# A change to a kernel

A Trainium2 kernel in raw Bass. Each change is traced through the code before it is run; then its result is given, and at the end why.

## The inputs

From the reference program:

~~~python
D_MODEL = 1024
BATCH = 1
SEQ = 1024
DEPTH = 1
GRID_W = 64
CTX_LEN = 256
D_MIX = D_MODEL
D_ATTN = D_MIX // 2
D_POOL = D_MIX - D_ATTN
MLA_HEADS = 4
QK_NOPE_DIM = 128
QK_ROPE_DIM = 64
QK_HEAD_DIM = QK_NOPE_DIM + QK_ROPE_DIM
V_HEAD_DIM = D_ATTN // MLA_HEADS
Q_LORA_RANK = 256
KV_LORA_RANK = 128
ROPE_AXIS_DIM = QK_ROPE_DIM // 2
ROPE_BASE = 10000.0
POOL_WINDOWS = (2, 4, 8, 16)
POOL_GROUPS = len(POOL_WINDOWS)
POOL_GROUP_DIM = D_POOL // POOL_GROUPS
Q_BLOCK = 128
NORM_EPS = 1e-6
OFF_CQ = 0
OFF_CKV = OFF_CQ + Q_LORA_RANK
OFF_KR = OFF_CKV + KV_LORA_RANK
OFF_GA = OFF_KR + QK_ROPE_DIM
OFF_PIN = OFF_GA + D_ATTN
OFF_GP = OFF_PIN + D_POOL
D_IN_PROJ = OFF_GP + D_POOL
DEPTH_2 = 2
N_EVEN = (DEPTH_2 + 1) // 2
N_ODD = DEPTH_2 // 2
CHUNK = 64
EPS = 1e-6
RET_HEADS = 4
RET_DV = D_MODEL // 2 // RET_HEADS
RET_DK = RET_DV
GLA_HEADS = 4
GLA_DV = D_MODEL // 2 // GLA_HEADS
GLA_DK = GLA_DV // 2
GLA_RANK = 16
GLA_TAU = 16.0
AB_IN = sum(AB_SIZES)
HGRN_DK = 128
def setup_inputs(seed=0):
    out = dict(first_inputs(seed))
    for name, value in second_inputs(seed + 1).items():
        if name != "x":
            out[name + "_2"] = value
    return out
def setup_inputs(seed=0):
    import zlib
    import numpy as np
    out = dict(_drawn_inputs(seed))
    spreads = {}
    factors = {'ctx': 6.634,
     'c_ctx': 3.5,
     'b_mod': 3.04,
     'q_lora_g': 8.0,
     'kv_lora_g': 6.098,
     'q_norm_g': 8.0,
     'k_norm_g': 8.0,
     'pool_scale': 2.733,
     'norm_mix_g_2': 2.807,
     'norm_ffn_g_2': 7.829,
     'final_norm_g_2': 8.098,
     'gla_b_a2_2': 3.723,
     'ret_norm_g_2': 21.721,
     'gla_norm_g_2': 8.0,
     'hgrn_lb_logits_2': 7.348,
     'hgrn_norm_g_2': 24.822}
    for name, (base, spread) in spreads.items():
        noise = np.random.default_rng([zlib.crc32(name.encode()), seed]).standard_normal(out[name].shape)
        drawn = base * np.exp(spread * noise) if base else spread * noise
        out[name] = __import__('jax').numpy.asarray(drawn.astype(out[name].dtype))
    for name, factor in factors.items():
        out[name] = (out[name] * factor).astype(out[name].dtype)
    return out
~~~

## The kernel

This version passes the check below. Parts that the changes do not touch are left out, as marked.

~~~python
import math
from contextlib import ExitStack, contextmanager
import numpy as np
import concourse.bass as bass
from concourse import mybir
P = 128
F32 = mybir.dt.float32
I32 = mybir.dt.int32
U32 = mybir.dt.uint32
ALU = mybir.AluOpType
ACT = mybir.ActivationFunctionType
AX = mybir.AxisListType
ds = bass.ds
D = 1024
T = 1024
CTX = 256
NT = T // P
NC_T = CTX // P
KD = D // P
HEADS = 4
NOPE, ROPE = 128, 64
QK = NOPE + ROPE
LORA_Q, LORA_KV = 256, 128
LR = LORA_Q + LORA_KV + ROPE
# ... lines 25 to 28 left out
FF_T = D_FF // P
# ... lines 30 to 36 left out
LEVELS = (64, 32, 16, 8, 4, 2, 1)
# ... lines 38 to 43 left out
def shape_constants():
# ... lines 45 to 63 left out
    right = [np.concatenate([np.arange(b + s, b + 2 * s) for b in range(0, P, 2 * s)]) for s in LEVELS]
# ... lines 65 to 68 left out
def stage(nc, name, *sems):
    handles = [nc.alloc_semaphore(f"{name}_{s}") for s in sems]
    with nc.Block() as block:
        yield (block, *handles)
    nc.clear_and_free_semaphores(handles)
    nc.all_engine_barrier()
# ... lines 75 to 77 left out
    def at(self, off, *shape):
        n = math.prod(shape)
        ap = self.t[:, off:off + n]
        if len(shape) == 2:
            return ap.rearrange("p (a b) -> p a b", a=shape[0])
        if len(shape) == 3:
            return ap.rearrange("p (a b c) -> p a b c", a=shape[0], b=shape[1])
        return ap
# ... lines 86 to 148 left out
def project(nc, g, name, K, groups, w_src, nb, wbufs, evac, early=(), then=None, early_sem=0):
    early_by = [(b + early_sem, g.n_early[b + early_sem]) for b in early]
    G = len(groups)
# ... lines 152 to 221 left out
def blocks_of(w, c0, width):
    v = w.rearrange("(k p) n -> p k n", p=P)
    return lambda n: v[:, :, ds(c0 + n * width, width)] if not isinstance(n, int) else v[:, :, c0 + n * width:c0 + (n + 1) * width]
def front_stage(nc, g, I):
    A = g.arena
# ... lines 227 to 230 left out
    w0, w1, w_lr = A.at(8192, KD, 512), A.at(12288, KD, 512), A.at(12288, KD, LR)
# ... lines 232 to 238 left out
    wq, wkv = A.at(39872, 2, HEADS * QK), A.at(41408, HEADS * 256)
# ... lines 240 to 245 left out
    W = T + PAD
    pt, s2, s4, inv = A.at(12288, 4, W), A.at(43584, W), A.at(44624, W), A.at(45664, T)
# ... lines 248 to 263 left out
        before = [min(FILL, n + n // 2) for n in (i, i + 1)]
# ... lines 265 to 269 left out
    with stage(nc, "front", *names) as (block, cvec, rest, x0, x1, x2, x3, x4, x5, x6, x7, x8, x9, m0, m1, m2, m3, m4, m5, m6, m7, m_gate, w_l, w_ga, w_gp, w_pin,
# ... lines 271 to 273 left out
        x_in, m_in, br_out = (x0, x1, x2, x3, x4, x5, x6, x7, x8, x9), (m0, m1, m2, m3, m4, m5, m6, m7), (br0, br1)
# ... lines 275 to 468 left out
        def _(dve):
# ... lines 470 to 552 left out
            def heads(t):
                both = (0, 1) if t < NT else (1,)
# ... lines 555 to 616 left out
        def _(act):
# ... lines 618 to 634 left out
            def take_low_rank(t):
                act.wait_ge(lr_mm, t + 1)
                bank = g.ps[:, 6 + t % 2, :]
# ... lines 638 to 690 left out
def attention_stage(nc, g, I):
    A = g.arena
# ... lines 693 to 698 left out
    ht = A.at(16384, KD, T)
# ... lines 700 to 966 left out
def project_one_reader(nc, g, name, K, groups, w_src, nb, wbufs, evac, early=(), write_after=None):
    G, NB = len(groups), 8
# ... lines 969 to 1014 left out
def ffn_stage(nc, g, I, xt):
    A = g.arena
    w_gate, w_up, w_down = (I[n].rearrange("a k n -> (a k) n") for n in ("ffn_w_gate_2", "ffn_w_up_2", "ffn_w_down_2"))
    wg, wu = blocks_of(w_gate, 0, P), blocks_of(w_up, 0, P)
    w_next = blocks_of(I["c_w_in_2"].rearrange("a k n -> (a k) n"), D, 512)
    buf = [w.rearrange("p k n -> p (k n)")[:, 0:KD * 2 * P].rearrange("p (k n) -> p k n", k=KD) for w in g.w]
    h, tmp, ht = A.at(24576, FF_T, T), A.at(47104, 4, 512), A.at(16384, KD, T)
# ... lines 1022 to 1024 left out
    K = FF_T // 2
    down_rows = w_down.rearrange("(k p) n -> p k n", p=P)
    PIECES = ((0, 4), (4, 8), (8, K))
    low = [A.at(10240, 4, 512), A.at(14336, 4, 512), A.at(8192, K - 8, 512)]
    high, spare = A.at(16384, K, 512), A.at(12288, 4, 512)
# ... lines 1030 to 1057 left out
    with stage(nc, "ffn", *names) as (block, w0, w1, mm, silu, hidden, b11, b21, b22, b12, b21_again, piece, piece_used, combined, summed, dn_done, xadded, root, xs_made, n_tr, n_taken):
# ... lines 1059 to 1178 left out
        def _(dve):
# ... lines 1180 to 1185 left out
            LEFT = {2: ((2, 1), (2, 2), ALU.add), 6: ((2, 1), (1, 1), ALU.subtract), 5: ((1, 1), (1, 2), ALU.add), 1: ((1, 1), (2, 2), ALU.add), 7: ((1, 2), (2, 2), ALU.subtract)}
            def sum_tokens(n, parts=((0, 8), (8, K))):
# ... lines 1188 to 1190 left out
                for k0, k1 in parts:
                    one, two, op = LEFT[m]
# ... lines 1193 to 1288 left out
def mixer_zero_stage(nc, g, I):
    A = g.arena
    w = I["ab_w_in_2"].rearrange("a k n -> (a k) n")
    w_ab = I["ab_w_out_2"].rearrange("a k n -> (a k) n")
    F, H, L, HALF = 2, HEADS, NLEV - 1, P // 2
# ... lines 1294 to 1297 left out
    ht = g.ht
    wb, wg, wo = [A.at(8192, KD, 512), A.at(12288, KD, 512)], [A.at(24576, KD, 512), A.at(28672, KD, 512)], [A.at(12288, KD, 512), A.at(8192, KD, 512)]
    QT, KT, KK, AV, BQ, BK, BV, LA = 0, 512, 1024, 1536, 2048, 2304, 2560, 3072
    z = g.z_dram
    by_chunk = z.rearrange("c p w -> p c w")
# ... lines 1303 to 1308 left out
    m1, m2 = A.at(48640, 512), A.at(41216, 512)
# ... lines 1310 to 1318 left out
    gate = [A.at(47104 + 1024 * b, D) for b in range(2)]
# ... lines 1320 to 1325 left out
    early = list(g.n_early)
# ... lines 1327 to 1354 left out
    with stage(nc, "m0", *names) as (block, consts, pos_in, w0, w1, wg0, wg1, wo0, wo1, mm, v_taken, ba_taken, b_taken, zed, ln_made, la_made,
# ... lines 1356 to 1360 left out
        w_in, wg_in, wo_in, z_in = (w0, w1), (wg0, wg1), (wo0, wo1), (z_in0, z_in1)
        v_out, b_out, la_out, q_out, t_out, k_out = (vout0, vout1), (bout0, bout1), (laout0, laout1), (qout0, qout1), (tout0, tout1), (kout0, kout1, kout2)
# ... lines 1363 to 1637 left out
        def _(dve):
# ... lines 1639 to 1695 left out
            def mid(c, s):
                left, _ = halves(G[c % 2], s)
                return left[:, :, :, s - 1:s].broadcast_to([P, F, P // (2 * s), s])
            def differences(c, m):
# ... lines 1700 to 1702 left out
                left, right = halves(e[lev % 2], s)
                V.tensor_tensor(left, mid(c, s), halves(G[c % 2], s)[0], ALU.subtract)
                V.tensor_tensor(right, halves(G[c % 2], s)[1], mid(c, s), ALU.subtract).then_inc(diff, 1)
            def queries(c, m):
                lev, s = level(c, m), LEVELS[m - 1]
                left, right = halves(e[lev % 2], s)
# ... lines 1709 to 1732 left out
            def decays(c):
                dve.wait_ge(z_in[c % 2], 16 * (c // 2 + 1))
                for f in range(F):
                    last = V.tensor_tensor_scan(G[c % 2][:, f, :], g.ones, part(c, LA, F, P)[:, f, :], 0.0, ALU.mult, ALU.add)
                last.then_inc(g_made, 1)
                dve.drain()
                if c:
                    dve.wait_ge(trk, c)
                V.tensor_tensor(ek, G[c % 2][:, :, P - 1:P].broadcast_to([P, F, P]), G[c % 2], ALU.subtract).then_inc(ekd, 1)
# ... lines 1742 to 1788 left out
            def take_x(t):
                dve.wait_ge(n1t, t + 1)
                V.tensor_tensor(ht[:, :, t * P:(t + 1) * P], g.ps[:, x_bank(t):x_bank(t) + 2, :].rearrange("p a (k t) -> p (a k) t", t=P), g.ffn_g[:, 0:8].unsqueeze(2).broadcast_to([P, KD, P]), ALU.mult).then_inc(ht_taken, 1)
# ... lines 1792 to 1798 left out
            for b in range(2):
                dve.wait_ge(v_out[b], 16 * 8)
                dve.wait_ge(t_out[b], 16 * 4)
            for c in range(NT + 2):
# ... lines 1803 to 1830 left out
                if c + 1 < NT:
                    decays(c + 1)
# ... lines 1833 to 1852 left out
        def _(act):
            def take_value(i):
                p = i if i < 8 else BVAL + i - 8
                act.wait_ge(mm, p + 1)
                if i >= 2:
                    act.wait_ge(v_out[i % 2], 16 * (i // 2))
                nc.scalar.activation(vs[i % 2], g.ps[:, p % 6, :], ACT.Copy).then_inc(v_taken, 1)
            def take_turned(s):
                act.wait_ge(turned, s + 1)
                if s < 8:
                    if s >= 2:
                        act.wait_ge(q_out[s % 2], 16 * (s // 2))
                    nc.scalar.activation(qts[s % 2], g.ps[:, 6 + s % 2, :], ACT.Copy).then_inc(tr_taken, 1)
                else:
                    if s >= 10:
                        act.wait_ge(t_out[s % 2], 16 * ((s - 8) // 2))
                    for h in range(H):
                        last = nc.scalar.activation(kts[s % 2][:, h * P:(h + 1) * P], g.ps[:, 6 + s % 2, h * P:(h + 1) * P], ACT.Copy, scale=1.0 / CHUNK_DECAY[h])
                    last.then_inc(tr_taken, 1)
            for i in range(8):
                take_value(i)
            for h in range(2):
                act.wait_ge(mm, BA + h + 1)
                nc.scalar.activation(bat[0:16, h * 512:(h + 1) * 512], g.ps[0:16, (BA + h) % 6, :], ACT.Copy).then_inc(ba_taken, 1)
            for i in range(8):
# ... lines 1878 to 1880 left out
                nc.scalar.activation(bqs[i % 2], g.ps[:, (BQK + i) % 6, :], ACT.Copy, scale=64 ** -0.5 if i < 4 else 1.0).then_inc(b_taken, 1)
# ... lines 1882 to 1885 left out
            for i in range(4):
# ... lines 1887 to 1889 left out
                nc.scalar.activation(ua[i % 2], ya[i % 2], ACT.Abs)
# ... lines 1891 to 1893 left out
                nc.scalar.activation(ua[i % 2], ua[i % 2], ACT.Ln, bias=1.0).then_inc(ln_made, 1)
            for s in range(16):
                take_turned(s)
                if s >= 14:
                    take_value(8 + s - 14)
# ... lines 1899 to 1920 left out
            for i in range(10, 16):
                take_value(i)
# ... lines 1923 to 1926 left out
            for b in range(3):
                act.wait_ge(k_out[b], 16 * key_stores(13 + (b + 2) % 3))
            for b in range(2):
                act.wait_ge(q_out[b], 16 * 4)
                act.wait_ge(t_out[b], 16 * 4)
            for c in range(NT + 2):
# ... lines 1933 to 1939 left out
                if before:
                    nc.scalar.activation(sq, ss, ACT.Sqrt, scale=1.0 / P, bias=g.eps[:, 0:1]).then_inc(root, 1)
                if last_but:
                    nc.scalar.activation(sq1, ss1, ACT.Sqrt, scale=1.0 / D, bias=g.eps[:, 0:1]).then_inc(root1, 1)
                if now:
# ... lines 1945 to 1948 left out
                    nc.scalar.activation(kd, g.ps[:, 2 * (turn_of(c, 3) % 2), 0:256].rearrange("p (f n) -> p f n", n=P), ACT.Copy).then_inc(kd_made, 1)
                    exps(c, 3)
                if before:
# ... lines 1952 to 1954 left out
                    nc.scalar.activation(ot[:, 0:4, :], g.ps[:, 4, :].rearrange("p (f n) -> p f n", n=P), ACT.Copy, scale=norm_r)
                    nc.scalar.activation(ot[:, 4:8, :], g.ps[:, 5, :].rearrange("p (f n) -> p f n", n=P), ACT.Copy, scale=norm_g).then_inc(ot_ready, 1)
                if now:
                    exps(c, 4)
                    exps(c, 5)
                    for n in range(2):
# ... lines 1961 to 1963 left out
                        nc.scalar.activation(gate[c % 2][:, n * 512:(n + 1) * 512], g.ps[:, 6 + n, :], ACT.Silu).then_inc(gate_made, 1)
# ... lines 1965 to 1971 left out
def layer_zero(nc, g, I):
    A = g.arena
    w_gate, w_up = I["ffn_w_gate_2"].rearrange("a k n -> (a k) n"), I["ffn_w_up_2"].rearrange("a k n -> (a k) n")
    g.first_up = [A.at(28672 + 2048 * b, KD, 2 * P) for b in range(2)]
    g.next_weights = lambda b, i: (g.first_up[b][:, :, i * P:(i + 1) * P], blocks_of((w_gate, w_up)[i], 0, P)(b))
# ... lines 1977 to 1979 left out
    ffn_stage(nc, g, I, g.ht)
    for b in range(2):
        g.n_early[b] += 16
def project_scalar(nc, g, name, K, groups, w_src, wbuf, evac, early=None):
    early_by = g.n_early[early] if early is not None else 0
    with stage(nc, name, "w", "mm", "ev") as (block, landed, mm, ev):
        @block.sync
        def _(sp):
            if early is None:
                sp.dma_start(wbuf, w_src(0)).then_inc(landed, 16)
        @block.tensor
        def _(pe):
            if early is None:
                pe.wait_ge(landed, 16)
            else:
                pe.wait_ge(g.early[early], early_by)
# ... lines 1996 to 2012 left out
def mixer_one_stage(nc, g, I):
    A = g.arena
    w = I["c_w_in_2"].rearrange("a k n -> (a k) n")
    w_c = I["c_w_out_2"].rearrange("a k n -> (a k) n")
# ... lines 2017 to 2027 stand in the diff
    lf, lk = A.at(47104, D), A.at(48128, F, P)
    x = [A.at(24576 + 1024 * b, D) for b in range(2)]
    G, Gk, eq, kc = ([A.at(26624 + 2048 * i + 1024 * b, F, P) for b in range(2)] for i in range(4))
    ek, kd = A.at(34816, F, P), A.at(35840, F, P)
# ... lines 2032 to 2036 left out
    gate = [A.at(18432 + 1024 * b, D) for b in range(2)]
# ... lines 2038 to 2045 left out
    cdiff = g.small.at(88, 8)
    by_chunk = "c p f t -> p c f t"
    x_out = g.moved[0]
    early = list(g.n_early)
    def halves(t, s):
        y = t.rearrange("p f (b u s) -> p f b u s", u=2, s=s)
        return y[:, :, :, 0, :], y[:, :, :, 1, :]
    def level(c, m):
        return L * c + m - 1
    def score_of(lev):
# ... lines 2056 to 2077 stand in the diff
            sp.dma_start(norm_col, I["hgrn_norm_g_2"].rearrange("a (p n) -> (a p) n", n=1)).then_inc(const_in, 16)
            sp.dma_start(wr, I["moe_router_2"].rearrange("a (k p) e -> p (a k) e", p=P)).then_inc(const_in, 16)
            for c in range(NT):
# ... lines 2081 to 2123 stand in the diff
                sp.dma_start(v[c], g.v_dram[c * P:(c + 1) * P, :]).then_inc(v_in[c], 16)
            for c in range(NT + 2):
                if c + 1 < NT:
                    sp.wait_ge(gk_made, c + 1)
                    sp.wait_ge(kc_made, c + 1)
                    sp.dma_start(lf, g.lf_dram[c + 1].rearrange("p f t -> p (f t)")).then_inc(lf_in, 16)
                    sp.dma_start(lk, g.lk_dram[c + 1]).then_inc(lk_in, 16)
                t = c - 2
                if t >= 0:
                    sp.wait_ge(xadded, 2 * t + 2)
                    sp.dma_start(g.x_dram[t * P:(t + 1) * P, :], x[t % 2]).then_inc(x_stored[t % 2], 16)
                    sp.wait_ge(xs_made, t + 1)
                    sp.dma_start(g.h_dram[t * P:(t + 1) * P, :], xs).then_inc(xs_st, 16)
                    if c < NT:
                        sp.wait_ge(n3t, t + 1)
                        sp.wait_ge(x_stored[t % 2], 16 * (t // 2 + 1))
                        sp.dma_start(x[c % 2], g.x_dram[c * P:(c + 1) * P, :]).then_inc(x_in[c % 2], 16)
                if c + 2 < NT:
                    sp.wait_ge(gg_done, 2 * c + 2)
                    sp.dma_start(hc[c % 2], g.ht_dram[c + 2]).then_inc(h_in[c % 2], 16)
                    sp.wait_ge(o_done, c + 1)
                    sp.dma_start(q[c % 2], g.q_dram[c + 2]).then_inc(q_in[c % 2], 16)
                    sp.dma_start(v[c % 2], g.v_dram[(c + 2) * P:(c + 3) * P, :]).then_inc(v_in[c % 2], 16)
# ... lines 2147 to 2150 left out
        def _(pe):
            def scores(c, i):
# ... lines 2153 to 2155 left out
                if i < 2:
                    pe.wait_ge(kc_made, c + 1)
                    pe.wait_ge(q_in[c % 2], 16 * (c // 2 + 1))
# ... lines 2159 to 2179 left out
            def gates(c, i):
                n, k0 = i // 2, i % 2 * 4
                if k0 == 0:
                    pe.wait_ge(h_in[c % 2], 16 * (c // 2 + 1))
                    pe.wait_ge(wg_in[n], 16)
                    if c >= 2:
                        pe.wait_ge(xadded, 2 * (c - 2) + n + 1)
                for k in range(k0, k0 + 4):
                    last = nc.tensor.matmul(g.ps[:, 6 + n, :], hc[c % 2][:, k, :], wg[n][:, k, :], start=(k == 0), stop=(k == KD - 1))
                if k0:
                    last.then_inc(gg_done, 1)
            def outputs(t, i):
                n, k0 = i // 2, i % 2 * 4
                if k0 == 0:
                    pe.wait_ge(ot_ready, t + 1)
                    pe.wait_ge(wc_in[n], 16)
# ... lines 2196 to 2199 left out
                for k in range(k0, k0 + 4):
                    last = nc.tensor.matmul(g.ps[:, 6 + n, :], ot[:, k, :], wc[n][:, k, :], start=(k == 0), stop=(k == KD - 1))
# ... lines 2202 to 2227 left out
            def out(c):
# ... lines 2229 to 2231 left out
                elif c == 1:
# ... lines 2233 to 2237 left out
                    to = g.ps[:, 4 + h // 4, (h % 4) * P:(h % 4 + 1) * P]
                    last = nc.tensor.matmul(to, st[:, h, :], v[c % 2][:, h * P:(h + 1) * P], start=True, stop=(c == 0))
                    if c:
                        last = nc.tensor.matmul(to, eq[c % 2][:, h, :], state[(c - 1) % 2][:, h, :], start=False, stop=True)
# ... lines 2242 to 2263 stand in the diff
                now, before, last_but = c < NT, 1 <= c <= NT, c >= 2
                if now:
                    scores(c, 0)
                    scores(c, 1)
# ... lines 2268 to 2310 left out
        def _(dve):
            V = nc.vector
            def mid(t, c, s):
                left, _ = halves(t, s)
                return left[:, :, :, s - 1:s].broadcast_to([P, F, P // (2 * s), s])
            def differences(c, m):
# ... lines 2317 to 2321 left out
                V.tensor_tensor(er[lev % 2].rearrange("p f (b s) -> p f b s", s=s), halves(G[c % 2], s)[1], mid(G[c % 2], c, s), ALU.subtract).then_inc(diff, 1)
            def queries(c, m):
                lev, s = level(c, m), LEVELS[m - 1]
                dve.wait_ge(ex, lev + 1)
                if m == 1:
                    dve.wait_ge(q_in[c % 2], 16 * (c // 2 + 1))
# ... lines 2328 to 2341 left out
            def decays(c):
                dve.wait_ge(lf_in, 16 * (c + 1))
                for f in range(F):
                    last = V.tensor_tensor_scan(G[c % 2][:, f, :], g.ones, lf[:, f * P:(f + 1) * P], 0.0, ALU.mult, ALU.add)
                last.then_inc(g_made, 1)
                dve.drain()
                dve.wait_ge(lk_in, 16 * (c + 1))
                V.tensor_tensor(Gk[c % 2], lk, G[c % 2], ALU.subtract).then_inc(gk_made, 1)
                dve.drain()
            def last_decays(c):
                if c:
                    dve.wait_ge(trk, c)
                V.tensor_tensor(ek, Gk[c % 2], G[c % 2][:, :, P - 1:P].broadcast_to([P, F, P]), ALU.add).then_inc(ekd, 1)
            def state_queries(c):
                dve.wait_ge(e1, c + 1)
                dve.wait_ge(q_in[c % 2], 16 * (c // 2 + 1))
# ... lines 2358 to 2369 left out
            def normed(t):
# ... lines 2371 to 2373 left out
                for a in range(2):
                    half = slice(a * 512, (a + 1) * 512)
                    dve.wait_ge(squared, 2 * t + a + 1)
                    V.tensor_tensor(og[:, half], g.ps[:, 4 + a, :], gate[t % 2][:, half], ALU.mult)
# ... lines 2378 to 2382 left out
            def residual(t, n):
                dve.wait_ge(co_done, 2 * t + n + 1)
                dve.wait_ge(x_in[t % 2], 16 * (t // 2 + 1))
# ... lines 2386 to 2393 left out
            def take_logits(t):
                dve.wait_ge(lg_done, t + 1)
                V.tensor_scalar(g.lg[:, t, :], g.ps[:, logit_bank(t), 0:NE], rs3, None, ALU.mult).then_inc(lg_taken, 1)
                dve.drain()
# ... lines 2398 to 2403 stand in the diff
            dve.drain()
            V.tensor_scalar(g.ln_lb, lm, -1.0, None, ALU.mult)
            V.tensor_tensor(g.ln_1lb, la, lm, ALU.subtract)
            dve.drain()
# ... lines 2408 to 2441 stand in the diff
                take_value(i)
            dve.wait_ge(k_out, 16 * F)
            dve.wait_ge(f_out, 16 * F)
            V.memset(st, 0.0)
# ... lines 2446 to 2452 stand in the diff
                if now:
                    queries(c, 1)
                if last_but:
                    residual(c - 2, 1)
# ... lines 2457 to 2479 left out
                if c + 1 < NT:
                    decays(c + 1)
# ... lines 2482 to 2485 left out
                if c + 1 < NT:
                    last_decays(c + 1)
# ... lines 2488 to 2504 left out
        def _(act):
            def exps(c, m):
                lev, s = level(c, m), LEVELS[m - 1]
                act.wait_ge(diff, lev + 1)
                left = halves(kl[lev % 2], s)[0]
                nc.scalar.activation(left, left, ACT.Exp)
# ... lines 2511 to 2538 left out
            def root_x():
                nc.scalar.activation(sq3, ss3, ACT.Sqrt, scale=1.0 / D, bias=g.eps[:, 0:1]).then_inc(root3, 1)
            def take_x(t, half=None):
                if half is None:
                    act.wait_ge(n3t, t + 1)
                    nc.scalar.activation(ht3, g.ps[:, x_bank(t):x_bank(t) + 2, :].rearrange("p a (f n) -> p (a f) n", n=P), ACT.Copy).then_inc(ht3_ready, 1)
                else:
                    act.wait_ge(n3t, t + half + 1)
                    act.wait_ge(lg_done, t)
                    nc.scalar.activation(ht3[:, 4 * half:4 * half + 4, :], g.ps[:, x_bank(t) + half, :].rearrange("p (f n) -> p f n", n=P), ACT.Copy).then_inc(ht3_ready, 1)
            act.wait_ge(bound, 1)
            nc.scalar.activation(lb_, la, ACT.Abs)
            act.drain()
            nc.scalar.activation(lb_, lb_, ACT.Exp, scale=-1.0)
# ... lines 2553 to 2586 stand in the diff
                if c == NT:
                    squares_x(c - 2)
                    act.drain()
                    root_x()
# ... lines 2591 to 2594 left out
                if before:
                    act.drain()
                    nc.scalar.activation(sq, ss, ACT.Sqrt, scale=1.0 / P, bias=g.eps_q[:, 0:1]).then_inc(root, 1)
# ... lines 2598 to 2601 left out
                if now:
# ... lines 2603 to 2606 left out
                    nc.scalar.activation(kd, g.ps[:, 2:4, :].rearrange("p a (f n) -> p (a f) n", n=P), ACT.Copy).then_inc(kd_made, 1)
                    exps(c, 3)
                if before:
# ... lines 2610 to 2612 left out
                    nc.scalar.activation(ot, g.ps[:, 4:6, :].rearrange("p a (f n) -> p (a f) n", n=P), ACT.Copy, scale=norm_col).then_inc(ot_ready, 1)
# ... lines 2614 to 2623 left out
                if now:
                    exps(c, 5)
                    for n in range(2):
# ... lines 2627 to 2629 left out
                        nc.scalar.activation(gate[c % 2][:, n * 512:(n + 1) * 512], g.ps[:, 6 + n, :], ACT.Silu).then_inc(gate_made, 1)
# ... lines 2631 to 2640 left out
def layer_one_mixer(nc, g, I):
    A = g.arena
    g.x, g.ht = A.at(0, NT, D), A.at(16384, KD, T)
# ... lines 2644 to 2647 left out
def router(nc, g, S, sems):
# ... lines 2649 to 2655 left out
    posf, col, block, w12 = S.at(720, C), S.at(736, C), S.at(752, C), S.at(768, NT, 2)
# ... lines 2657 to 2664 left out
    def on_gpsimd(pool):
        nc.gpsimd.iota(iota8, [[1, NE]], base=0, channel_multiplier=0, allow_small_or_imprecise_dtypes=True)
        pool.drain().then_inc(iotas, 1)
        nc.gpsimd.tensor_tensor(exclusive, g.tri, g.ones, ALU.subtract)
# ... lines 2669 to 2695 left out
    def on_vector(dve):
# ... lines 2697 to 2704 left out
        v.tensor_tensor(w12[:, :, 0], g.top[:, :, 1], g.top[:, :, 0], ALU.subtract).then_inc(exped, 1)
# ... lines 2706 to 2710 left out
        step(v.tensor_scalar(cc[:, NE:Q], cnt, float(UNIT), 0.0, ALU.subtract, ALU.max))
# ... lines 2712 to 2718 left out
        step(v.tensor_tensor(base, rank, second, ALU.subtract))
        step(v.tensor_reduce(place, ahead, AX.X, ALU.add))
        step(v.tensor_tensor(more, place[:, NE:Q], place[:, 0:NE], ALU.subtract))
# ... lines 2722 to 2731 left out
        step(v.tensor_scalar(block, block, MAGIC, None, ALU.subtract))
# ... lines 2733 to 2751 left out
def expert_stage(nc, g, I, A, x, grow, out):
# ... lines 2753 to 2771 left out
    sems = (*ROUTE, "xg0", "xg1", "xg2", "xg3", "u0", "u1", "d0", "d1", "xt_tr", "xt", "up", "sg", "hid", "dn", "yt", "yt_tr", "yg", "yout", "zero",
            "places", "begin", "x_home", "ye0", "ye1", "ye2", "ye3", "added", "all_out", *(f"late{t}" for t in range(NT)), "sum", "root", "ready", "out")
    with stage(nc, "moe", *sems) as (block, *handles):
        route, (xg0, xg1, xg2, xg3, u0, u1, d0, d1, x_turned, xt_ready, up_done, silu, hidden, dn_done, yt_ready, y_turned, yg_ready, y_out, zeroed, places, begin, x_home, ye0, ye1, ye2, ye3, added, all_out, l0, l1, l2, l3, l4, l5, l6, l7, summed, root, ready, stored) = handles[:len(ROUTE)], handles[len(ROUTE):]
# ... lines 2776 to 2845 left out
        def _(dve):
# ... lines 2847 to 2890 left out
            def early(i):
# ... lines 2892 to 3035 left out
    A = g.arena
# ... lines 3037 to 3041 left out
    A = g.arena
# ... lines 3043 to 3046 left out
    g.x, g.ht = A.at(0, NT, D), A.at(16384, KD, T)
# ... lines 3048 to 3055 left out
def program(nc, I, out):
    with ExitStack() as cx:
# ... lines 3058 to 3063 left out
        g.ps = psum
# ... lines 3065 to 3081 left out
        g.early, g.n_early = [nc.alloc_semaphore(f"early{b}") for b in range(2)], [0, 0]
# ... lines 3083 to 3085 left out
        g.ln_lb, g.ln_1lb = sb("ln_lb", KD)[:, :], sb("ln_1lb", KD)[:, :]
# ... lines 3087 to 3094 left out
        g.x_dram = nc.dram_tensor("x_dram", (T, D), F32).ap()
        g.ht_dram, g.lf_dram, g.lk_dram, g.q_dram = (nc.dram_tensor(f"{n}_dram", (NT, P, KD, P), F32).ap() for n in ("ht", "lf", "lk", "q"))
        g.v_dram = nc.dram_tensor("v_dram", (T, D), F32).ap()
# ... lines 3098 to 3109 left out
    arrays, I = {}, {}
# ... lines 3111 to 3113 left out
        I[name] = nc.dram_tensor(f"in_{name}", a.shape, mybir.dt.from_np(a.dtype), kind="ExternalInput").ap()
# ... lines 3115 to 3117 left out
~~~

## The check

Each version is built for the chip and then run in the instruction-level simulator with its race detector on. The run must end, and the outputs must be finite and agree with the reference within bounds. A version can fail by a data race, a semaphore race, a deadlock, NaN or inf, wrong values, a read of memory that it has not written, or a refusal by the build. The simulator fills memory that was never written with NaN and refuses most reads of bytes that still belong to an earlier tile.

## Change 1, to the kernel above

~~~diff
--- before.py
+++ after.py
@@ -2017,11 +2017,16 @@
     F, H, L, HALF = KD, KD, NLEV - 1, P // 2
     S = L + 2
     ht, wb = A.at(16384, KD, T), [A.at(8192, KD, 512), A.at(12288, KD, 512)]
-    wg = [A.at(0, KD, 512), A.at(4096, KD, 512)]
-    wc = wb
+    wv = [A.at(0, KD, 512), A.at(4096, KD, 512)]
+    wg, wc = wb, wv
+    GROUPS = F
+    s1, s2, s3, s4 = (A.at(40960 + 2048 * i, 4, 512) for i in range(4))
+    a11, a12, a21, a22 = ht[:, 0:4, 0:512], ht[:, 4:8, 0:512], ht[:, 0:4, 512:T], ht[:, 4:8, 512:T]
+    both = [[A.at(24576 + 2048 * b + 1024 * a, T) for a in range(2)] for b in range(2)]
+    p1 = A.at(28672, 512)
+    t1, t2, t4 = (A.at(29184 + 512 * i, 4, P) for i in range(3))
     u1, y0, u2, lfo, lko = (A.at(35840 + 1024 * i, T) for i in range(5))
-    qo = [A.at(24576 + 512 * i, 512) for i in range(4)]
-    vo = [A.at(27648, 512), A.at(28160, 512), A.at(29696, 512), A.at(30208, 512)]
+    vo = [A.at(31744, 512), A.at(32256, 512), A.at(33792, 512), A.at(34304, 512)]
     q = [A.at(40960 + 1024 * b, F, P) for b in range(2)]
     v = [A.at(43008 + 1024 * b, D) for b in range(2)]
     hc = [A.at(45056 + 1024 * b, KD, P) for b in range(2)]
@@ -2056,22 +2061,27 @@
         return S * (lev // L) + lev % L + 2
     def x_bank(t):
         return 4 if t < NT - 2 else 2
+    def gate_of(n):
+        return wb[0][:, :, n % 4 * P:(n % 4 + 1) * P]
+    def rise_of(n):
+        return wb[1][:, :, n % 4 * P:(n % 4 + 1) * P]
+    def feature(m):
+        return m // 2 + 4 * (m % 2)
     def logit_bank(t):
         return 4 if t < NT - 2 else 0
-    names = ("const_in", "ht_out", "wg0", "wg1", "w0", "w1", "wc0", "wc1", "mm", "bound", "bounds", "ln1", "y_made", "f_taken", "ln2", "lf_made",
-             "k_out", "f_out", "q_taken", "qout0", "qout1", "qout2", "qout3", "v_taken", "vout0", "vout1", "vout2", "vout3",
+    names = ("const_in", "ht_out", "wg0", "wg1", "w0", "w1", "wc0", "wc1", "wq0", "wq1", "wq2", "wq3", "s_made", "t_made", "pm", "p1_made", "taken", "mm", "bound", "bounds", "ln1", "y_made", "f_taken", "ln2", "lf_made",
+             "k_out", "f_out", "q_taken", "qout0", "qout1", "v_taken", "vout0", "vout1", "vout2", "vout3",
              "lf_in", "lk_in", "q_in0", "q_in1", "v_in0", "v_in1", "h_in0", "h_in1", "x_in0", "x_in1", "zeroed",
              "g_made", "gk_made", "e1", "kc_made", "ekd", "ek_made", "eq_made", "sc", "picked", "diff", "ex", "ql_made", "trk", "kd_made", "kdv", "updated",
              "o_done", "squared", "root", "og_made", "ot_tr", "ot_ready", "gg_done", "gate_made", "co_done", "xadded", "root3", "xs_made", "n3t", "ht3_ready", "lg_done", "lg_taken", "x_st0", "x_st1", "xs_st", "wr_made")
-    with stage(nc, "m1", *names) as (block, const_in, ht_out, wg0, wg1, w0, w1, wc0, wc1, mm, bound, bounds, ln1, y_made, f_taken, ln2, lf_made,
-                                     k_out, f_out, q_taken, qout0, qout1, qout2, qout3, v_taken, vout0, vout1, vout2, vout3,
+    with stage(nc, "m1", *names) as (block, const_in, ht_out, wg0, wg1, w0, w1, wc0, wc1, wq0, wq1, wq2, wq3, s_made, t_made, pm, p1_made, taken, mm, bound, bounds, ln1, y_made, f_taken, ln2, lf_made,
+                                     k_out, f_out, q_taken, qout0, qout1, v_taken, vout0, vout1, vout2, vout3,
                                      lf_in, lk_in, q_in0, q_in1, v_in0, v_in1, h_in0, h_in1, x_in0, x_in1, zeroed,
                                      g_made, gk_made, e1, kc_made, ekd, ek_made, eq_made, sc, picked, diff, ex, ql_made, trk, kd_made, kdv, updated,
                                      o_done, squared, root, og_made, ot_tr, ot_ready, gg_done, gate_made, co_done, xadded, root3, xs_made, n3t, ht3_ready, lg_done, lg_taken, x_st0, x_st1, xs_st, wr_made):
         wg_in, w_in, wc_in = (wg0, wg1), (w0, w1), (wc0, wc1)
-        q_out, v_out = (qout0, qout1, qout2, qout3), (vout0, vout1, vout2, vout3)
+        q_out, v_out, w_q = (qout0, qout1), (vout0, vout1, vout2, vout3), (wq0, wq1, wq2, wq3)
         q_in, v_in, h_in, x_in, x_stored = (q_in0, q_in1), (v_in0, v_in1), (h_in0, h_in1), (x_in0, x_in1), (x_st0, x_st1)
-        first_col = (D, D + 512, 0, 512, 2 * D, 2 * D + 512)
         @block.sync
         def _(sp):
             sp.dma_start(mask[:, 0:P + L * HALF], I["half_mask"]).then_inc(const_in, 16)
@@ -2081,43 +2091,52 @@
                 sp.dma_start(g.ht_dram[c].rearrange("p k t -> p k t"), ht[:, :, c * P:(c + 1) * P]).then_inc(ht_out, 16)
             sp.wait_ge(x_out, 16 * NT)
             for n in range(2):
-                sp.dma_start(wg[n], blocks_of(w, 3 * D, 512)(n)).then_inc(wg_in[n], 16)
-            for n in range(6):
-                for j in range(8):
-                    i = n % 2 * 8 + j
-                    if n < 2:
-                        if i % 2:
-                            f = i // 2
-                            sp.wait_ge(f_taken, f + 1)
-                            sp.dma_start(g.lk_dram.rearrange(by_chunk)[:, :, f, :], lko.rearrange("p (c t) -> p c t", t=P)).then_inc(k_out, 16)
-                            sp.wait_ge(lf_made, f + 1)
-                            sp.dma_start(g.lf_dram.rearrange(by_chunk)[:, :, f, :], lfo.rearrange("p (c t) -> p c t", t=P)).then_inc(f_out, 16)
-                    elif n < 4:
-                        f, h = i // 2, i % 2
-                        sp.wait_ge(q_taken, i + 1)
-                        sp.dma_start(g.q_dram.rearrange(by_chunk)[:, 4 * h:4 * h + 4, f, :], qo[i % 4].rearrange("p (c t) -> p c t", t=P)).then_inc(q_out[i % 4], 16)
-                    else:
-                        sp.wait_ge(v_taken, i + 1)
-                        sp.dma_start(g.v_dram[j * P:(j + 1) * P, (n - 4) * 512:(n - 3) * 512], vo[i % 4]).then_inc(v_out[i % 4], 16)
-                if n + 2 < 6:
-                    sp.wait_ge(mm, 8 * (n + 1))
-                    sp.dma_start(wb[n % 2], blocks_of(w, first_col[n + 2], 512)(0)).then_inc(w_in[n % 2], 16)
-                else:
-                    sp.wait_ge(mm, 8 * (n + 1))
-                    sp.dma_start(wc[n % 2], blocks_of(w_c, 0, 512)(n - 4)).then_inc(wc_in[n % 2], 16)
-                if n == 1:
+                sp.dma_start(wv[n], blocks_of(w, 2 * D, 512)(n)).then_inc(w_in[n], 16)
+            def next_columns(n):
+                sp.wait_ge(pm, 7 * (n + 1))
+                for b in range(2):
+                    sp.dma_start(wb[b][:, :, n * P:(n + 1) * P], blocks_of(w, 512 * b + n * P, P)(0)).then_inc(w_q[n], 16)
+            def store_keys(m):
+                sp.wait_ge(f_taken, m + 1)
+                sp.dma_start(g.lk_dram.rearrange(by_chunk)[:, :, feature(m), :], lko.rearrange("p (c t) -> p c t", t=P)).then_inc(k_out, 16)
+            def store_decays(m):
+                sp.wait_ge(lf_made, m + 1)
+                sp.dma_start(g.lf_dram.rearrange(by_chunk)[:, :, feature(m), :], lfo.rearrange("p (c t) -> p c t", t=P)).then_inc(f_out, 16)
+            next_columns(0)
+            for n in range(1, 5):
+                if n > 1:
+                    store_decays(2 * n - 3)
+                store_keys(2 * n - 2)
+                store_decays(2 * n - 2)
+                store_keys(2 * n - 1)
+                if n < 4:
+                    next_columns(n)
+            store_decays(F - 1)
+            for i in range(F):
+                if i == 6:
+                    sp.wait_ge(pm, 7 * GROUPS)
                     sp.wait_ge(f_out, 16 * F)
                     sp.wait_ge(k_out, 16 * F)
                     sp.dma_start(lf, g.lf_dram[0].rearrange("p f t -> p (f t)")).then_inc(lf_in, 16)
                     sp.dma_start(lk, g.lk_dram[0]).then_inc(lk_in, 16)
-                if n == 3:
-                    for b in range(4):
-                        sp.wait_ge(q_out[b], 16 * 4)
-                    sp.wait_ge(ht_out, 16 * NT)
-                    for c in range(2):
-                        sp.dma_start(q[c], g.q_dram[c]).then_inc(q_in[c], 16)
-                        sp.dma_start(hc[c], g.ht_dram[c]).then_inc(h_in[c], 16)
-                        sp.dma_start(x[c], g.x_dram[c * P:(c + 1) * P, :]).then_inc(x_in[c], 16)
+                sp.wait_ge(q_taken, i + 1)
+                sp.dma_start(g.q_dram.rearrange(by_chunk)[:, :, feature(i), :], both[i // 2 % 2][i % 2].rearrange("p (c t) -> p c t", t=P)).then_inc(q_out[i // 2 % 2], 16)
+            for n in range(2):
+                sp.dma_start(wg[n], blocks_of(w, 3 * D, 512)(n)).then_inc(wg_in[n], 16)
+            for b in range(2):
+                sp.wait_ge(q_out[b], 16 * 4)
+            sp.wait_ge(ht_out, 16 * NT)
+            for c in range(2):
+                sp.dma_start(q[c], g.q_dram[c]).then_inc(q_in[c], 16)
+                sp.dma_start(hc[c], g.ht_dram[c]).then_inc(h_in[c], 16)
+                sp.dma_start(x[c], g.x_dram[c * P:(c + 1) * P, :]).then_inc(x_in[c], 16)
+            for n in range(2):
+                for j in range(8):
+                    i = 8 * n + j
+                    sp.wait_ge(v_taken, i + 1)
+                    sp.dma_start(g.v_dram[j * P:(j + 1) * P, n * 512:(n + 1) * 512], vo[i % 4]).then_inc(v_out[i % 4], 16)
+                sp.wait_ge(mm, 8 * (n + 1))
+                sp.dma_start(wc[n], blocks_of(w_c, 0, 512)(n)).then_inc(wc_in[n], 16)
             for b in range(4):
                 sp.wait_ge(v_out[b], 16 * 4)
             for c in range(2):
@@ -2242,22 +2261,41 @@
                 last.then_inc(o_done, 1)
             for b in range(2):
                 pe.wait_ge(g.early[b], early[b])
-            for n in range(6):
+            def product(n, bank, left, right):
+                for k in range(4):
+                    last = nc.tensor.matmul(g.ps[:, 4 * (n % 2) + bank, :], right[:, k, :], left[:, k, :], start=(k == 0), stop=(k == 3))
+                last.then_inc(pm, 1)
+            for n in range(GROUPS):
+                gate, rise = gate_of(n), rise_of(n)
+                if n >= 4:
+                    pe.wait_ge(w_q[n - 4], 32)
                 if n >= 2:
-                    pe.wait_ge(w_in[n % 2], 16 * (n // 2))
+                    pe.wait_ge(taken, 6 * (n - 2) + 4)
+                product(n, 0, a11, gate[:, 0:4, :])
+                if n >= 2:
+                    pe.wait_ge(taken, 6 * (n - 1))
+                product(n, 2, a12, gate[:, 4:8, :])
+                pe.wait_ge(t_made, 2 * n + 1)
+                product(n, 1, s2, t2)
+                pe.wait_ge(s_made, 1)
+                product(n, 3, s3, rise[:, 0:4, :])
+                pe.wait_ge(p1_made, n + 1)
+                product(n, 0, s1, t1)
+                pe.wait_ge(taken, 6 * n + 2)
+                pe.wait_ge(t_made, 2 * n + 2)
+                product(n, 1, a22, t4)
+                pe.wait_ge(taken, 6 * n + 1)
+                product(n, 2, s4, rise[:, 4:8, :])
+            for n in range(2):
+                pe.wait_ge(w_in[n], 16)
                 for j in range(8):
                     i = 8 * n + j
-                    if 8 <= i < 24:
-                        pe.wait_ge(f_taken, (i - 8) // 2 + 1)
-                    elif 24 <= i < 40:
-                        pe.wait_ge(q_taken, i - 23)
-                    elif i >= 40:
-                        pe.wait_ge(v_taken, i - 39)
+                    if i < 8:
+                        pe.wait_ge(taken, 6 * (GROUPS - 1) if j < 4 else 6 * GROUPS)
+                    else:
+                        pe.wait_ge(v_taken, i - 7)
                     for k in range(KD):
-                        if n < 4:
-                            last = nc.tensor.matmul(g.ps[:, j, :], wb[n % 2][:, k, j // 2 * P:(j // 2 + 1) * P], ht[:, k, j % 2 * 512:(j % 2 + 1) * 512], start=(k == 0), stop=(k == KD - 1))
-                        else:
-                            last = nc.tensor.matmul(g.ps[:, j, :], ht[:, k, j * P:(j + 1) * P], wb[n % 2][:, k, :], start=(k == 0), stop=(k == KD - 1))
+                        last = nc.tensor.matmul(g.ps[:, j, :], ht[:, k, j * P:(j + 1) * P], wv[n][:, k, :], start=(k == 0), stop=(k == KD - 1))
                     last.then_inc(mm, 1)
             pe.wait_ge(v_taken, 16)
             for c in range(NT + 2):
@@ -2398,6 +2436,27 @@
                 V.max(g.top[:, t, :], g.lg[:, t, :])
                 dve.drain()
                 V.max_index(g.top_i[:, t, :], g.top[:, t, :], g.lg[:, t, :])
+            def weights_a(n):
+                gate, rise = gate_of(n), rise_of(n)
+                if n < 4:
+                    for b in range(2):
+                        dve.wait_ge(g.early[b], early[b])
+                else:
+                    dve.wait_ge(w_q[n - 4], 32)
+                V.tensor_tensor(t1, rise[:, 0:4, :], gate[:, 0:4, :], ALU.subtract)
+                dve.drain()
+                V.tensor_tensor(t2, rise[:, 4:8, :], t1, ALU.subtract)
+                V.tensor_tensor(rise[:, 0:4, :], rise[:, 4:8, :], rise[:, 0:4, :], ALU.subtract).then_inc(t_made, 1)
+            def weights_b(n):
+                dve.drain()
+                V.tensor_tensor(t4, gate_of(n)[:, 4:8, :], t2, ALU.subtract).then_inc(t_made, 1)
+            V.tensor_tensor(s1, a21, a22, ALU.add)
+            dve.drain()
+            V.tensor_tensor(s2, s1, a11, ALU.subtract)
+            weights_a(0)
+            V.tensor_tensor(s3, a11, a21, ALU.subtract)
+            V.tensor_tensor(s4, a12, s2, ALU.subtract).then_inc(s_made, 1)
+            weights_b(0)
             V.tensor_tensor(la, g.lb[:, 0:8], g.lb[:, 8:16], ALU.subtract).then_inc(bound, 1)
             dve.wait_ge(bound, 2)
             V.scalar_tensor_tensor(lm, la, 0.0, lc, ALU.max, ALU.add)
@@ -2408,34 +2467,75 @@
             V.tensor_tensor(cdiff, g.ln_1lb, g.ln_lb, ALU.subtract).then_inc(bounds, 1)
             dve.wait_ge(const_in, 48)
             V.tensor_tensor(wr, wr, g.ffn_g[:, 8:16].unsqueeze(2).broadcast_to([P, KD, NE]), ALU.mult).then_inc(wr_made, 1)
-            def forget_a(f):
-                both = g.ps[:, 2 * f % 8:2 * f % 8 + 2, :].rearrange("p a t -> p (a t)")
-                dve.wait_ge(ln1, f + 1)
-                V.scalar_tensor_tensor(y0, both, 0.0, u1, ALU.min, ALU.subtract).then_inc(y_made, 1)
-                dve.drain()
-                if f:
-                    dve.wait_ge(k_out, 16 * f)
-                V.scalar_tensor_tensor(lko, y0, g.ln_1lb[:, f:f + 1], both, ALU.add, ALU.subtract).then_inc(f_taken, 1)
-            def forget_b(f):
-                if f:
-                    dve.wait_ge(f_out, 16 * f)
+            def forget_a(m):
+                f, pre = feature(m), both[m // 2 % 2][m % 2]
+                dve.wait_ge(ln1, m + 1)
+                V.scalar_tensor_tensor(y0, pre, 0.0, u1, ALU.min, ALU.subtract).then_inc(y_made, 1)
+                dve.drain()
+                if m:
+                    dve.wait_ge(k_out, 16 * m)
+                V.scalar_tensor_tensor(lko, y0, g.ln_1lb[:, f:f + 1], pre, ALU.add, ALU.subtract).then_inc(f_taken, 1)
+            def forget_b(m):
+                f = feature(m)
+                if m:
+                    dve.wait_ge(f_out, 16 * m)
                 V.tensor_scalar(lfo, y0, g.ln_1lb[:, f:f + 1], g.ln_lb[:, f:f + 1], ALU.add, ALU.max)
                 dve.drain()
-                dve.wait_ge(ln2, f + 1)
+                dve.wait_ge(ln2, m + 1)
                 V.tensor_tensor(lfo, lfo, u2, ALU.add).then_inc(lf_made, 1)
-            for f in range(F + 1):
-                if f:
-                    forget_b(f - 1)
-                if f < F:
-                    forget_a(f)
-            decays(0)
-            last_decays(0)
+            for n in range(GROUPS):
+                one, two = both[n % 2]
+                low, high = slice(0, 512), slice(512, T)
+                def bank(j):
+                    return g.ps[:, 4 * (n % 2) + j, :]
+                dve.drain()
+                if n >= 6:
+                    dve.wait_ge(q_out[n % 2], 32)
+                dve.wait_ge(p1_made, n + 1)
+                dve.wait_ge(pm, 7 * n + 2)
+                V.tensor_tensor(one[:, low], p1, bank(2), ALU.add).then_inc(taken, 1)
+                dve.wait_ge(pm, 7 * n + 3)
+                V.tensor_tensor(two[:, low], p1, bank(1), ALU.add).then_inc(taken, 1)
+                dve.drain()
+                dve.wait_ge(pm, 7 * n + 4)
+                V.tensor_tensor(one[:, high], two[:, low], bank(3), ALU.add).then_inc(taken, 1)
+                if 1 <= n <= 4:
+                    if n > 1:
+                        forget_b(2 * n - 3)
+                    dve.drain()
+                    forget_a(2 * n - 2)
+                dve.drain()
+                dve.wait_ge(pm, 7 * n + 5)
+                V.tensor_tensor(two[:, high], one[:, high], bank(0), ALU.add)
+                V.tensor_tensor(two[:, low], two[:, low], bank(0), ALU.add).then_inc(taken, 1)
+                if n + 1 < GROUPS:
+                    weights_a(n + 1)
+                dve.drain()
+                dve.wait_ge(pm, 7 * n + 6)
+                V.tensor_tensor(one[:, high], one[:, high], bank(1), ALU.add).then_inc(taken, 1)
+                if n + 1 < GROUPS:
+                    weights_b(n + 1)
+                dve.wait_ge(pm, 7 * n + 7)
+                V.tensor_tensor(two[:, low], two[:, low], bank(2), ALU.add).then_inc(taken, 1)
+                if 1 <= n <= 4:
+                    forget_b(2 * n - 2)
+                    dve.drain()
+                    forget_a(2 * n - 1)
+                if n == 4:
+                    dve.drain()
+                    forget_b(F - 1)
             def take_value(i):
-                dve.wait_ge(mm, 33 + i)
+                dve.wait_ge(mm, i + 1)
                 if i >= 4:
                     dve.wait_ge(v_out[i % 4], 16 * (i // 4))
                 V.tensor_copy(vo[i % 4], g.ps[:, i % 8, :]).then_inc(v_taken, 1)
-            for i in range(6):
+            for i in range(3):
+                take_value(i)
+            for b in range(2):
+                dve.wait_ge(q_out[b], 16 * 4)
+            decays(0)
+            last_decays(0)
+            for i in range(3, 6):
                 take_value(i)
             state_queries(0)
             for i in range(6, 16):
@@ -2446,7 +2546,7 @@
             V.memset(kl[0], 0.0)
             V.memset(kl[1], 0.0)
             dve.drain()
-            dve.wait_ge(mm, 48)
+            dve.wait_ge(mm, 16)
             differences(0, 1)
             for c in range(NT + 2):
                 now, before, last_but = c < NT, 1 <= c <= NT, c >= 2
@@ -2553,34 +2653,49 @@
             act.drain()
             nc.scalar.activation(lc, lb_, ACT.Ln, bias=1.0).then_inc(bound, 1)
             act.wait_ge(bounds, 1)
-            for f in range(F + 1):
-                if f < F:
-                    act.wait_ge(mm, 2 * f + 2)
-                    if f:
-                        act.wait_ge(y_made, f)
-                    nc.scalar.activation(u1, g.ps[:, 2 * f % 8:2 * f % 8 + 2, :].rearrange("p a t -> p (a t)"), ACT.Abs)
-                if f:
-                    act.wait_ge(y_made, f)
-                    if f >= 2:
-                        act.wait_ge(lf_made, f - 1)
-                    nc.scalar.activation(u2, y0, ACT.Abs, bias=cdiff[:, f - 1:f])
+            def take_first(n):
+                act.wait_ge(pm, 7 * n + 1)
+                if n:
+                    act.wait_ge(taken, 6 * (n - 1) + 2)
+                nc.scalar.activation(p1, g.ps[:, 4 * (n % 2), :], ACT.Copy).then_inc(p1_made, 1)
+            def forgets(m):
+                if m < F:
+                    act.wait_ge(taken, 6 * (m // 2) + 5 + m % 2)
+                    if m:
+                        act.wait_ge(y_made, m)
+                    nc.scalar.activation(u1, both[m // 2 % 2][m % 2], ACT.Abs)
+                if m:
+                    act.wait_ge(y_made, m)
+                    if m >= 2:
+                        act.wait_ge(lf_made, m - 1)
+                    nc.scalar.activation(u2, y0, ACT.Abs, bias=cdiff[:, feature(m - 1):feature(m - 1) + 1])
                 act.drain()
-                if f < F:
+                if m < F:
                     nc.scalar.activation(u1, u1, ACT.Exp, scale=-1.0)
-                if f:
+                if m:
                     nc.scalar.activation(u2, u2, ACT.Exp, scale=-1.0)
                 act.drain()
-                if f:
+                if m:
                     nc.scalar.activation(u2, u2, ACT.Ln, bias=1.0).then_inc(ln2, 1)
-                if f < F:
+                if m < F:
                     nc.scalar.activation(u1, u1, ACT.Ln, bias=1.0).then_inc(ln1, 1)
+            def queries_of(n):
+                for a in range(2):
+                    act.wait_ge(taken, 6 * n + 5 + a)
+                    q_pre = both[n % 2][a]
+                    nc.scalar.activation(q_pre, q_pre, ACT.Silu).then_inc(q_taken, 1)
+            for n in range(GROUPS):
+                take_first(n)
+                if 1 <= n <= 4:
+                    forgets(2 * n - 2)
+                    forgets(2 * n - 1)
+                if n == 4:
+                    forgets(F)
+                if n >= 5:
+                    queries_of(n - 1)
+            queries_of(GROUPS - 1)
             chunk_exps(0)
             key_exps(0)
-            for i in range(16):
-                act.wait_ge(mm, 17 + i)
-                if i >= 4:
-                    act.wait_ge(q_out[i % 4], 16 * (i // 4))
-                nc.scalar.activation(qo[i % 4], g.ps[:, i % 8, :], ACT.Silu).then_inc(q_taken, 1)
             exps(0, 1)
             for c in range(NT + 2):
                 now, before, last_but = c < NT, 1 <= c <= NT, c >= 2
~~~

### Trace

1. The hunks, in the diff's order.
- Buffers: `wv` at 0..8192; `wg, wc = wb, wv`; s1..s4 at 40960..49152; `both` at 24576..28672; p1 at 28672; t1, t2, t4 at 29184..30720; vo moved to 31744, 32256, 33792, 34304; qo dropped.
- Helpers and names: `gate_of`, `rise_of`, `feature`; new wq0-3, s_made, t_made, pm, p1_made, taken; qout2 and qout3 dropped.
- Sync: V weights, column reloads, key/decay/query stores, then wg, q, hc, x, V stores, wc.
- PE: seven products per group over eight groups, then 16 V tiles.
- DVE: weight combinations, recombination, forgets, value copies.
- The wait on mm goes from 48 to 16.
- ACT: `take_first`, `forgets`, `queries_of`.

2. Algebra: are the seven products the right ones? With A = (tokens, k) and B = (k, gate or rise), s1=A21+A22, s2=s1-A11, s3=A11-A21, s4=A12-s2. Also t1=B12-B11, t2=B22-t1, and rise low becomes B22-B12. t4=B21-t2 has the opposite sign to the usual form, so it is added. Recombined: one low=P1+A12·B21; one high=P1+s2t2+s3t3+a22·t4; two high=P1+s2t2+s3t3+s1t1; two low=P1+s2t2+s1t1+s4·B22. These are C11, C21, C22 and C12. The signs close.

3. Features: group n<4 takes column block n of wb[0] (feature n) and of wb[1] (feature n+4). `feature(2n)`=n and `feature(2n+1)`=n+4. Groups 4 to 7 reload `512 * b + n * P`, which are query columns, and `feature(i)` matches. `both[i // 2 % 2]` has the parity of group 4+i//2. It agrees.

4. PSUM in group n, base 4(n%2): pm 7n+1..7n+7 fill banks 0,2,1,3,0,1,2. Is a bank refilled before it is read? The second bank 0 product waits `p1_made, n + 1`; bank 1 waits taken 6n+2; bank 2 waits 6n+1. Group n+2 waits taken 6n+4 for bank 0 and 6n+6 before the rest. For group 2 these are 4 and 6. Each engine's reads are of banks PE is not writing, so the Trainium skill's bank collision rule (PSUM page) is kept between PE and its readers. In the V phase tiles 0..3 wait taken 42 (group 6 done) and tiles 4..7 wait 48; tile 8 waits v_taken 1, the reader of bank 0. Closed.

5. Single t buffers: `weights_a(n + 1)` follows the DVE wait on pm 7n+5, after PE has read t1 and t2. `weights_b(n + 1)` follows pm 7n+6, after t4. The in-place rise write belongs to other columns than PE reads then. The reads of t2 and rise low wait t_made 2n+1, issued after t2 on the in-order DVE queue. s2 is drained before that increment; s1, s3 and s4 come under s_made.

6. Same-engine read-after-write: the Trainium skill (VectorE page) warns that the pipeline flush is no visibility fence. s1→s2 has a drain; t1→t2 has one; t2→t4 opens with `dve.drain()`. two low→one high has a drain; one high→two high has one; the later one high and two low updates follow another. ACT chains keep `act.drain()`. Closed.

7. Column reloads: `next_columns(0)` waits pm 7, so group 0 has finished with block 0, DVE's rise write included through t_made. Both DMAs add to w_q[0], and the waits are for 32, the full total. Needed first by weights_a(4) in group 3, it was issued during group 1. Block 3 waits pm 28 and is needed in group 6. No cycle.

8. Forget handshake. Group 1: ACT forgets(0) waits taken 5, gives ln1=1; DVE forget_a(0) gives y_made 1. forgets(1) waits taken 6 and y_made 1, gives ln2=1 and ln1=2; DVE forget_b(0), forget_a(1). Group 2: forgets(2) needs y_made 2 and lf_made 1, both present; DVE forget_b(1) needs ln2 2 and f_out 16, forget_a(2) needs k_out 32. Sync has by then stored decays(0) and keys(1). Group 4: forgets(8) needs y_made 8 and lf_made 7, and the last forget_b(7) needs ln2 8 and f_out 112, from store_decays(6). Does y0 get overwritten while ACT reads it? forget_a(m) waits ln1 m+1, issued after ACT's read for m-1. Closed.

9. p1 and `both`: take_first(n) waits taken 6(n-1)+2, after both DVE reads of p1. Group 5 overwrites both[1] from group 3, whose forgets 6 and 7 ended in group 4. Group 6 waits q_out[0] 32 (i=0,1), group 7 waits q_out[1] 32 (i=2,3). i=4,5 cannot be issued before group 6 has passed its wait, so no mixed increments. At i=6 sync waits pm 56; group 7 needs only stores 2 and 3, already issued. No deadlock.

10. Reused arena space. lf and lk (47104..49152) cover s4 and load after pm 56, f_out 128 and k_out 128. q, v, hc cover the rest of s1..s4 and load later. x covers both[0] and loads after q_out 64. decays(0) writes G[0] (26624) over both[1][0] and Gk[0] over p1/t1, after DVE waits both q_out at 64 and pm 56. wg goes over wb after pm 56; wv loads after x_out; wc over wv after mm 8 and 16.

11. New vo places overlap eq[1] (31744..32768) and kc[1] (33792..34816). Can chunk 1 write them while a V store reads? Both need decays(1), which needs lf_in 32; sync issues that load only after `sp.wait_ge(v_out[b], 16 * 4)`. eq[0], kc[0] and ek (34816) are disjoint from vo. Closed.

12. V-phase progress: DVE takes three values, then waits for q stores that do not depend on V. take_value(4) needs v_out[0] 16, issued after wg, q, hc and x loads, whose waits are q_out 64 and ht_out. state_queries(0) needs q_in, issued before the V stores. The later mm 16 wait equals the 16 V tiles.

13. Build: names and the unpacking agree in order; seven more semaphores net, within the 256 on the core, of which some are reserved. Operands are 128-column stationary and 512-column moving, one bank out. DVE instructions take at most one PSUM input. Buffers placed on left-out lines, and any wait on mm there, cannot be checked.

14. Forecast: no printed line leaves a fault. The riskiest new access is the vo reuse of eq[1] and kc[1], held by the v_out waits before the lf load; next the single t1/t2/t4, held by pm 7n+5 and 7n+6. The extra fp32 additions should only cost rounding. A pass is expected.

Verdict before the run: it passes the check (chance of passing: 82 in 100).

### Result

The version passed the check. It also gave the right result on a Trainium2 chip.

## Why change 1 passed

A near version failed with a semaphore race:

~~~text
SemaphoreRace: SP (I-9061) increments semaphore 132:m1_q_out from 32 to 48 and is not ordered after DVE (I-11514)'s wait for it >= 32, which can be met by SP (I-9057) (incremented it to 16), SP (I-9059) (incremented it to 32) and also by SP (I-9059) (incremented it to 32) and this update: on hardware the wait may pass after either.
~~~

From that version to this one (the hunks that bear on the fault; 4 others are left out):

~~~diff
--- before.py
+++ after.py
@@ -2070,16 +2070,16 @@
     def logit_bank(t):
         return 4 if t < NT - 2 else 0
-    names = ("const_in", "ht_out", "wg0", "wg1", "w0", "w1", "wc0", "wc1", "wq", "s_made", "t_made", "pm", "p1_made", "taken", "mm", "bound", "bounds", "ln1", "y_made", "f_taken", "ln2", "lf_made",
-             "k_out", "f_out", "q_taken", "q_out", "v_taken", "vout0", "vout1", "vout2", "vout3",
+    names = ("const_in", "ht_out", "wg0", "wg1", "w0", "w1", "wc0", "wc1", "wq0", "wq1", "wq2", "wq3", "s_made", "t_made", "pm", "p1_made", "taken", "mm", "bound", "bounds", "ln1", "y_made", "f_taken", "ln2", "lf_made",
+             "k_out", "f_out", "q_taken", "qout0", "qout1", "v_taken", "vout0", "vout1", "vout2", "vout3",
              "lf_in", "lk_in", "q_in0", "q_in1", "v_in0", "v_in1", "h_in0", "h_in1", "x_in0", "x_in1", "zeroed",
              "g_made", "gk_made", "e1", "kc_made", "ekd", "ek_made", "eq_made", "sc", "picked", "diff", "ex", "ql_made", "trk", "kd_made", "kdv", "updated",
              "o_done", "squared", "root", "og_made", "ot_tr", "ot_ready", "gg_done", "gate_made", "co_done", "xadded", "root3", "xs_made", "n3t", "ht3_ready", "lg_done", "lg_taken", "x_st0", "x_st1", "xs_st", "wr_made")
-    with stage(nc, "m1", *names) as (block, const_in, ht_out, wg0, wg1, w0, w1, wc0, wc1, wq, s_made, t_made, pm, p1_made, taken, mm, bound, bounds, ln1, y_made, f_taken, ln2, lf_made,
-                                     k_out, f_out, q_taken, q_out, v_taken, vout0, vout1, vout2, vout3,
+    with stage(nc, "m1", *names) as (block, const_in, ht_out, wg0, wg1, w0, w1, wc0, wc1, wq0, wq1, wq2, wq3, s_made, t_made, pm, p1_made, taken, mm, bound, bounds, ln1, y_made, f_taken, ln2, lf_made,
+                                     k_out, f_out, q_taken, qout0, qout1, v_taken, vout0, vout1, vout2, vout3,
                                      lf_in, lk_in, q_in0, q_in1, v_in0, v_in1, h_in0, h_in1, x_in0, x_in1, zeroed,
                                      g_made, gk_made, e1, kc_made, ekd, ek_made, eq_made, sc, picked, diff, ex, ql_made, trk, kd_made, kdv, updated,
                                      o_done, squared, root, og_made, ot_tr, ot_ready, gg_done, gate_made, co_done, xadded, root3, xs_made, n3t, ht3_ready, lg_done, lg_taken, x_st0, x_st1, xs_st, wr_made):
         wg_in, w_in, wc_in = (wg0, wg1), (w0, w1), (wc0, wc1)
-        v_out = (vout0, vout1, vout2, vout3)
+        q_out, v_out, w_q = (qout0, qout1), (vout0, vout1, vout2, vout3), (wq0, wq1, wq2, wq3)
         q_in, v_in, h_in, x_in, x_stored = (q_in0, q_in1), (v_in0, v_in1), (h_in0, h_in1), (x_in0, x_in1), (x_st0, x_st1)
         @block.sync
@@ -2121,8 +2121,9 @@
                     sp.dma_start(lk, g.lk_dram[0]).then_inc(lk_in, 16)
                 sp.wait_ge(q_taken, i + 1)
-                sp.dma_start(g.q_dram.rearrange(by_chunk)[:, :, feature(i), :], both[i // 2 % 2][i % 2].rearrange("p (c t) -> p c t", t=P)).then_inc(q_out, 16)
+                sp.dma_start(g.q_dram.rearrange(by_chunk)[:, :, feature(i), :], both[i // 2 % 2][i % 2].rearrange("p (c t) -> p c t", t=P)).then_inc(q_out[i // 2 % 2], 16)
             for n in range(2):
                 sp.dma_start(wg[n], blocks_of(w, 3 * D, 512)(n)).then_inc(wg_in[n], 16)
-            sp.wait_ge(q_out, 16 * F)
+            for b in range(2):
+                sp.wait_ge(q_out[b], 16 * 4)
             sp.wait_ge(ht_out, 16 * NT)
             for c in range(2):
@@ -2490,5 +2491,5 @@
                 dve.drain()
                 if n >= 6:
-                    dve.wait_ge(q_out, 16 * 2 * (n - 5))
+                    dve.wait_ge(q_out[n % 2], 32)
                 dve.wait_ge(p1_made, n + 1)
                 dve.wait_ge(pm, 7 * n + 2)
~~~

The easiest place to break was the reuse of `both` for the queries. Group 6 overwrites `both[0]` while the DMAs for i=0,1 may still be reading it. The guard is `dve.wait_ge(q_out[n % 2], 32)` with the store's `.then_inc(q_out[i // 2 % 2], 16)`. Only stores 0 and 1 can bring q_out[0] to 32. Store 4 needs q_taken 5, hence taken 41, which DVE reaches only after group 6's wait. Group 7 has the same shape with stores 2 and 3 on q_out[1].

The near version put all stores on one `q_out` and waited `16 * 2 * (n - 5)`, which is 32 at n=6. Store 2 needs only q_taken 3, from group 5, so nothing orders it after that wait, and SP does not wait for stores 0 and 1 before issuing it, so nothing orders it after their increments either. The message says this: I-9061 takes the semaphore from 32 to 48 and is not ordered after DVE's wait for 32. I-9057, I-9059 and I-9061 are likely stores 0, 1 and 2.

The rule comes from the message and from the Trainium skill's DMA page: two DMAs in flight on one semaphore can fill the count before the first has fully landed. On a chip, the wait could pass with store 0 or 1 unfinished and its source overwritten (not run).

The trace in hindsight. The forecast was right. Step 9 decided it: "i=4,5 cannot be issued before group 6 has passed its wait, so no mixed increments". The recount agrees: store 4 needs taken 41, while group 6 makes its wait after taken 36. What the near version lacked is this order for store 2, the next store on its one `q_out`, so its increments could mix. Steps 4, 5, 7, 8 and 11 recount correctly, among them taken 42 and 48 for the V tiles, `ln2` 8 and `f_out` 112 for the last `forget_b`, and the vo slots inside eq[1] and kc[1]. Step 13 left the buffers and mm waits on left-out lines open, and step 14 assumed that the extra additions only cost rounding. The result settles both for these inputs.

To carry over. When a change lets several DMAs run ahead on buffers that are reused, check for each wait below the final total whether a later DMA on the same semaphore can be issued both before that wait passes and before the increments it counts have all arrived. Count which stores feed each slot's semaphore.
